# A change to a kernel

A Trainium2 kernel in Tile for eight cores. Each change is traced through the code before it is run; then its result is given, and at the end why.

## The inputs

From the reference program:

~~~python
D_MODEL = 2048
BATCH = 1
SEQ = 256
DEPTH = 1
CHUNK = 64
M_WIDTH = D_MODEL // 2
R_WIDTH = D_MODEL - M_WIDTH
M_HEADS = 4
M_HEAD_DIM = M_WIDTH // M_HEADS
R_BLOCKS = 8
R_BLOCK_DIM = R_WIDTH // R_BLOCKS
CONV_WIDTH = 4
LRU_C = 8.0
N_GROUPS = 4
EXPERTS_PER_GROUP = 8
N_EXPERTS = N_GROUPS * EXPERTS_PER_GROUP
TOP_K = 2
D_EXPERT = D_MODEL // 4
MOE_BLOCK = 128
EPS = 1e-6
IN_SPLITS = [M_WIDTH, M_WIDTH, M_WIDTH, M_WIDTH, M_HEADS, M_HEADS, R_WIDTH, R_WIDTH]
IN_WIDTH = sum(IN_SPLITS)
kernel_name = 'hybrid_mlstm_rglru_hmoe_block'
_first_inputs = setup_float32
_narrow_inputs = setup_float32
~~~

The reference program's inputs, by name, type and shape, before any split over the cores:

~~~text
x: bfloat16 [1, 256, 2048]
c: bfloat16 [1, 2048]
w_ada: bfloat16 [1, 2048, 12288]
b_ada: bfloat16 [1, 12288]
w_in: bfloat16 [1, 2048, 6152]
b_gates: bfloat16 [1, 8]
conv_qk: bfloat16 [1, 4, 2048]
mh_norm_g: bfloat16 [1, 1024]
lru_conv_w: bfloat16 [1, 4, 1024]
lru_conv_b: bfloat16 [1, 1024]
w_lru_a: bfloat16 [1, 8, 128, 128]
b_lru_a: bfloat16 [1, 1024]
w_lru_x: bfloat16 [1, 8, 128, 128]
b_lru_x: bfloat16 [1, 1024]
lru_lambda: bfloat16 [1, 1024]
lru_norm_g: bfloat16 [1, 1024]
w_out: bfloat16 [1, 2048, 2048]
w_group: bfloat16 [1, 2048, 4]
b_group: bfloat16 [1, 4]
w_router: bfloat16 [1, 2048, 32]
b_router: bfloat16 [1, 32]
w_e_gate: bfloat16 [1, 32, 2048, 512]
w_e_up: bfloat16 [1, 32, 2048, 512]
w_e_down: bfloat16 [1, 32, 512, 2048]
final_g: bfloat16 [2048]
~~~

## The kernel

This version passes the check below. Parts that the changes do not touch are left out, as marked.

~~~python
import numpy as np
from contextlib import ExitStack
from concourse import bass, mybir
BF = mybir.dt.bfloat16
F32 = mybir.dt.float32
I32 = mybir.dt.int32
OP = mybir.AluOpType
AF = mybir.ActivationFunctionType
AX = mybir.AxisListType
A4 = ("core_a", "core_b")
A8 = ("core_a", "core_b", "hbm")
ALL = [list(range(8))]
EPS = 1e-6
LN64 = 4.1588830833596715
def input_shard_spec():
    return {
        "mh_norm_g": (None, A4),
        "lru_conv_w": (None, None, A4),
        "lru_conv_b": (None, A4),
        "b_lru_a": (None, A4),
        "b_lru_x": (None, A4),
        "lru_lambda": (None, A4),
# ... lines 23 to 30 left out
def kernel(tc, ins, outs):
    nc = tc.nc
    V, S, G, T, Y = nc.vector, nc.scalar, nc.gpsimd, nc.tensor, nc.sync
    NU = 7
    tab = np.zeros((8, 140), np.float32)
    for r in range(8):
        tab[r, r] = 1.0
# ... lines 38 to 40 left out
        tab[r, 84:108] = 1.0
        tab[r, 108:116] = 128.0
    sel_tab = nc.inline_tensor(tab)
    pid = nc.partition_id()
    h4 = pid // 2
    par = pid % 2
    with tc.sbuf_pool(name="cst", bufs=1) as cst, tc.sbuf_pool(name="wring", bufs=11) as wring, \
            tc.sbuf_pool(name="big", bufs=3) as big, tc.sbuf_pool(name="sm", bufs=2) as sm, \
            tc.psum_pool(name="pa", bufs=4) as pa, tc.psum_pool(name="pb", bufs=4) as pb:
        def bank(pool=pb):
            return pool.tile([128, 512], F32, name="bank")
        def wtile():
            return wring.tile([128, 4096], BF, name="w")
        def bigt(dt=BF):
            return big.tile([128, 4096], BF, name="bigt")
        ag1 = cst.tile([128, 8, 4], F32, name="ag1")
        agh = cst.tile([128, 8, 38], F32, name="agh")
        yall = cst.tile([128, 8, 2, 256], BF, name="yall")
        x1all = cst.tile([128, 8, 2, 256], BF, name="x1all")
        lgall = cst.tile([128, 8, 2, 37], F32, name="lgall")
        rs = yall
        fin = x1all
        fss = cst.tile([128, 8, 2], F32, name="fss")
        stream = []
        def dep(inst, other, sync=False):
            tc.add_manual_dep(inst.ins, other.ins.name, mybir.DependencyInfo(mybir.DependencyClass.Sync if sync else mybir.DependencyClass.NoSync, mybir.DependencyReason.DATA), reason="order")
        def bulk1(out, in_, **kw):
            d = Y.dma_start(out=out, in_=in_, **kw)
            if len(stream) >= 4:
                dep(d, stream[-4], True)
            stream.append(d)
        def bulk(out, in_, split, **kw):
            for q in range(4):
                if split == 1 and out.shape[1] == 2:
                    o, i = out[:, q // 2, (q % 2) * 1024:(q % 2 + 1) * 1024], in_[:, q // 2, (q % 2) * 1024:(q % 2 + 1) * 1024]
                else:
                    w = out.shape[1] // 4
                    o, i = out[:, q * w:(q + 1) * w], in_[:, q * w:(q + 1) * w]
                bulk1(o, i, **kw)
        def table(name, after):
            p = S.preload_act_table_set(name)
            if after is not None:
                dep(p, after)
            return p
        cT = cst.tile([128, 16], BF, name="cT")
        Y.dma_start(out=cT[:], in_=ins["c"][0].rearrange("(p a) -> p a", a=16))
        prow = cst.tile([14, 256], BF, name="prow")
        cq = ins["conv_qk"][0].rearrange("j (g c) -> j g c", g=2)
        Y.dma_start(out=prow[0:4, :], in_=cq[:, 0, bass.ds(h4 * 256, 256)])
        x_sb = big.tile([128, 2, 2048], BF, name="bigt")
# ... lines 91 to 93 left out
        idf = cst.tile([128, 128], F32, name="idf")
        G.memset(idf[:], 0.0)
        G.affine_select(out=idf[:], in_=idf[:], compare_op=OP.not_equal, fill=1.0, base=0, pattern=[[-1, 128]], channel_multiplier=1)
        brow = cst.tile([6, 256], BF, name="brow")
        G.dma_start(out=brow[:], in_=ins["b_ada"][0].rearrange("(s r c) -> s r c", s=6, r=8)[:, bass.ds(pid, 1), :].rearrange("s r c -> s (r c)"))
        G.dma_start(out=prow[4:8, :], in_=cq[:, 1, bass.ds(h4 * 256, 256)])
        for i, n in enumerate(["mh_norm_g", "lru_conv_b", "b_lru_a", "b_lru_x", "lru_lambda", "lru_norm_g"]):
            G.dma_start(out=prow[8 + i:9 + i, :], in_=ins[n][:])
        G.dma_start(out=prow[0:4, :], in_=ins["lru_conv_w"][0], cond=par > 0)
        wav = ins["w_ada"][0].rearrange("(p a) (s r c) -> p a s r c", p=128, s=6, r=8)
        wada = {}
        def load_ada(s):
            t = wtile()
            v = t[:].rearrange("p (a c) -> p a c", c=256)
            bulk(v, wav[:, :, s, bass.ds(pid, 1), :].rearrange("p a r c -> p a (r c)"), 8)
            wada[s] = v
        load_ada(1)
        load_ada(0)
        wr = cst.tile([128, 2, 36], BF, name="wr")
        bg = cst.tile([1, 8], BF, name="bg")
        brt = cst.tile([1, 36], BF, name="brt")
        fgb = cst.tile([128, 256], BF, name="fgb")
        wlr = cst.tile([128, 2, 2, 128], BF, name="wlr")
        oh = cst.tile([128, 140], F32, name="oh")
        xsh = cst.tile([128, 2, 256], BF, name="xsh")
        wiv = ins["w_in"][0].rearrange("(a p) c -> p a c", p=128)
        c0 = par * 4104
        def load_in(c, cond=None):
            t = wtile()
            v = t[:].rearrange("p (a c) -> p a c", c=256)
            kw = {} if cond is None else dict(cond=cond)
            bulk(v, wiv[:, :, bass.ds(c, 256)], 8, **kw)
            return v
# ... lines 127 to 129 left out
        wg = cst.tile([128, 16, 8], BF, name="wg")
        Y.dma_start(out=wg[:], in_=wiv[:, :, 4096:4104])
        G.dma_start(out=oh[:], in_=sel_tab[bass.ds(pid, 1), :].rearrange("o c -> (o c)").partition_broadcast(128))
        G.dma_start(out=bg[:], in_=ins["b_gates"][:])
# ... lines 134 to 138 left out
        G.dma_start(out=wr[:, :, 0:4], in_=ins["w_group"][0].rearrange("(i p) c -> p i c", p=128))
        G.dma_start(out=wr[:, :, 4:36], in_=ins["w_router"][0].rearrange("(i p) c -> p i c", p=128))
        G.dma_start(out=brt[:, 0:4], in_=ins["b_group"][:])
        G.dma_start(out=brt[:, 4:36], in_=ins["b_router"][:])
# ... lines 143 to 150 left out
        wex0 = []
        for k, n_ in enumerate(("w_e_gate", "w_e_up", "w_e_down")):
# ... lines 153 to 159 left out
        idb = cst.tile([128, 128], BF, name="idb")
        V.tensor_copy(idb[:], idf[:])
        onef = cst.tile([128, 128], F32, name="onef")
        V.memset(onef[:], 1.0)
        oneb = cst.tile([128, 256], BF, name="oneb")
        V.memset(oneb[:], 1.0)
        e6 = cst.tile([6, 6, 2], BF, name="e6")
        V.memset(e6[:], 0.0)
        V.tensor_copy(e6[:, :, 0], idf[0:6, 0:6])
        upf = cst.tile([128, 128], F32, name="upf")
        G.affine_select(out=upf[:], in_=onef[:], compare_op=OP.is_ge, fill=0.0, base=0, pattern=[[1, 128]], channel_multiplier=-1)
        sub = cst.tile([128, 128], BF, name="sub")
        G.affine_select(out=sub[:], in_=oneb[:, 0:128], compare_op=OP.is_gt, fill=0.0, base=0, pattern=[[1, 128]], channel_multiplier=-1)
        neg = cst.tile([128, 128], F32, name="neg")
        V.tensor_scalar(neg[:], upf[:], -1e30, 1e30, OP.mult, OP.add)
        e32 = cst.tile([128, 16, 128], BF, name="e32")
        e16 = cst.tile([128, 16], BF, name="e16")
        V.memset(e16[:], 0.0)
        V.tensor_tensor(e16[0:32, :], idf[0:32, 0:16], idf[0:32, 16:32], OP.add)
        G.tensor_copy(e32[:], e16[:].unsqueeze(2).broadcast_to([128, 16, 128]))
        iot = cst.tile([128, 256], BF, name="iot")
        G.iota(iot[:], pattern=[[1, 256]], base=1, channel_multiplier=0, allow_small_or_imprecise_dtypes=True)
        epst = cst.tile([128, 3], F32, name="epst")
# ... lines 183 to 185 left out
        eps = epst[:, 0:1]
        def rsq(out, ssum, scale, tb=None):
            i = S.activation(out, ssum, AF.Ln, bias=eps, scale=scale)
            if tb is not None:
                dep(i, tb)
            return S.activation(out, out, AF.Exp, scale=-0.5)
        with tc.collective(replica_groups=ALL, sems=11, shared_outs=[ag1[:], agh[:], yall[:], x1all[:], lgall[:], fss[:]]) as cc:
            ct = sm.tile([128, 16], F32, name="ct")
# ... lines 194 to 197 left out
            cs = sm.tile([128, 16], F32, name="cs")
            V.tensor_tensor(cs[:], ct[:], cT[:], OP.mult)
            chl = cst.tile([128, 16, 2], BF, name="chl")
            V.tensor_copy(chl[:, :, 0], cs[:])
            V.tensor_tensor(chl[:, :, 1], cs[:], chl[:, :, 0], OP.subtract)
            mod = cst.tile([128, 6, 2], F32, name="mod")
            def adaln(segs, after=None):
                p = bank()
                pv = p[:, 0:24].rearrange("p (s i k) -> p s i k", s=6, i=2)
# ... lines 207 to 216 left out
            ss = cst.tile([128, 3], F32, name="ss")
            rst = cst.tile([128, 2], F32, name="rst")
            sq = big.tile([128, 2, 2048], BF, name="bigt")
# ... lines 220 to 248 left out
            my1 = cst.tile([128, 4], F32, name="my1")
# ... lines 250 to 254 left out
            pc = cst.tile([128, 2, 14], F32, name="pc")
# ... lines 256 to 266 left out
            dg = mx.tile([128, 2, 2, 4, 128], BF, name="dg")
# ... lines 268 to 271 left out
            rawA = mx.tile([128, 2, 259], BF, name="rawA")
            rawB = mx.tile([128, 2, 259], BF, name="rawB")
# ... lines 274 to 284 left out
            ls = cst.tile([128, 2], F32, name="ls")
            lab = sm.tile([128, 2], F32, name="lab")
# ... lines 287 to 291 left out
            dep(lamf, lasth)
            def inproj(w, raw, after, mid=None):
                ps = [bank(pa), bank(pa)]
                for a in range(16):
# ... lines 296 to 304 left out
                return m
            def conv(k, raw, p, after=None):
                for i in range(2):
                    for j in range(4):
                        m = T.matmul(p[:, i * 256:(i + 1) * 256], dg[:, k, i, j, :], raw[:, i, j:j + 256], start=(j == 0), stop=(j == 3))
                        if after is not None:
                            dep(m, after)
                            after = None
                return m
# ... lines 314 to 321 left out
            ysend = cst.tile([128, 2, 256], BF, name="ysend")
            gm = mx.tile([128, 2, 2, 4], F32, name="gm")
            V.tensor_tensor(gm[:].rearrange("p t k c -> p (t k) c"), gp[:, 0:16].rearrange("p (t c) -> p t c", c=4),
                            oh[:, 32:36].unsqueeze(1).broadcast_to([128, 4, 4]), OP.mult)
            gif = mx.tile([128, 2, 2], F32, name="gif")
            V.tensor_reduce(gif[:].rearrange("p t k -> p (t k)"), gm[:].rearrange("p t k c -> p (t k) c"), AX.X, OP.add)
            ig, fg = gif[:, :, 0], gif[:, :, 1]
            lf = mx.tile([128, 2], F32, name="lf")
            ab = mx.tile([128, 2], F32, name="ab")
# ... lines 331 to 336 left out
            lfb = mx.tile([128, 2, 128], F32, name="lfb")
            for t in range(2):
                V.tensor_scalar(lfb[:, t], onef[:], lf[:, t:t + 1], None, OP.mult)
            fp = bank()
            def cums(after):
                dep(T.matmul(fp[:, 0:1], upf[:], lf[:, 0:1], start=True, stop=True), after)
                T.matmul(fp[:, 1:2], onef[:], lf[:, 0:1], start=True, stop=False)
                T.matmul(fp[:, 1:2], upf[:], lf[:, 1:2], start=False, stop=True)
                T.matmul(fp[:, 256:384], lfb[:, 0], upf[:], start=True, stop=True)
                T.matmul(fp[:, 384:512], lfb[:, 0], onef[:], start=True, stop=False)
                return T.matmul(fp[:, 384:512], lfb[:, 1], upf[:], start=False, stop=True)
            m = inproj(wB, rawB, m, cums)
            xr = mx.tile([128, 2, 256], F32, name="xr")
            xrb = mx.tile([128, 2, 256], BF, name="xrb")
# ... lines 351 to 353 left out
            ac = mx.tile([128, 2], F32, name="ac")
            V.tensor_tensor(ac[:], ig, fp[:, 0:2], OP.subtract)
            acb = mx.tile([128, 2], F32, name="acb")
            V.tensor_scalar(acb[:], ac[:], -LN64, None, OP.add)
            dgA = mx.tile([128, 2, 128], F32, name="dgA")
            for t in range(2):
                V.tensor_scalar(dgA[:, t], idf[:], ac[:, t:t + 1], None, OP.mult)
            wrf = cst.tile([128, 2, 36], F32, name="wrf")
            G.tensor_copy(wrf[:], wr[:])
            b8 = cst.tile([1, 36], F32, name="b8")
            G.tensor_scalar(b8[:], brt[:], 0.125, None, OP.mult)
            with tc.If(evn) as cnd:
# ... lines 366 to 368 left out
                zer = mx.tile([128, 256], F32, name="zer")
                V.memset(zer[:], 0.0)
                M = mx.tile([128, 256], F32, name="M")
                V.tensor_tensor_scan(M[:], ap[:, 0:256], zer[:], 0.0, OP.max, OP.max)
                X = mx.tile([128, 3, 128], F32, name="X")
# ... lines 374 to 376 left out
                E = mx.tile([128, 3, 128], F32, name="E")
                dep(S.activation(E[:, 0:2], X[:, 0:2], AF.Exp, bias=acb[:, 0:1], scale=-1.0), tb)
                S.activation(E[:, 2], X[:, 2], AF.Exp, bias=acb[:, 1:2], scale=-1.0)
                emb = mx.tile([128, 256], F32, name="emb")
# ... lines 381 to 385 left out
                for k, p in enumerate((cvA, cvB)):
                    th = mx.tile([128, 512], F32, name=f"th{k}")
                    lastk = S.activation(th[:], p[:], AF.Tanh, scale=0.5)
                    dep(lastk, tb)
                    qt = mx.tile([128, 2, 256], BF, name=f"qk{k}")
# ... lines 391 to 393 left out
                va = mx.tile([128, 2, 256], BF, name="va")
# ... lines 395 to 408 left out
                P = mx.tile([128, 3, 128], BF, name="P")
                V.tensor_tensor(P[:].rearrange("p a c -> p (a c)"), sp[:, 0:384], E[:].rearrange("p a c -> p (a c)"), OP.mult)
                og = mx.tile([128, 2, 256], F32, name="og")
                gh = mx.tile([128, 2], F32, name="gh")
                V.tensor_scalar(gh[:], pc[:, :, 8], 0.5, None, OP.mult)
                def oproj(i, lo, hi, p, after):
                    for a in range(lo, hi):
                        m = T.matmul(p[:, 0:256], wD[:, a, i * 128:(i + 1) * 128], hnT[:, a], start=(a == 0), stop=(a == 15))
                        if after is not None:
                            dep(m, after)
                            after = None
                    return m
# ... lines 421 to 426 left out
                den = mx.tile([128, 256], F32, name="den")
                d2 = mx.tile([128, 256], BF, name="d2")
# ... lines 429 to 434 left out
                nsq = mx.tile([128, 2, 256], BF, name="nsq")
# ... lines 436 to 449 left out
                ng = mx.tile([128, 2, 256], F32, name="nog")
# ... lines 451 to 463 left out
            with cnd.Else():
                hb = mx.tile([128, 2, 2], F32, name="hb")
# ... lines 466 to 468 left out
                for k in range(2):
                    p = bank()
                    tt = mx.tile([128, 2, 256], F32, name=f"tg{k}")
# ... lines 472 to 478 left out
                aa = mx.tile([128, 2, 256], F32, name="og")
# ... lines 480 to 482 left out
                ge = mx.tile([128, 2, 256], F32, name="th0")
                gq = mx.tile([128, 2, 256], F32, name="th1")
                V.scalar_tensor_tensor(gq[:], gr, 0.044715, gr, OP.mult, OP.mult)
                V.scalar_tensor_tensor(gq[:], gq[:], 1.0, gr, OP.add, OP.mult)
                tl_ = mx.tile([128, 2, 256], F32, name="tl")
# ... lines 488 to 504 left out
                ysq = mx.tile([128, 2, 256], BF, name="nsq")
                sp = bank()
                rr = mx.tile([128, 2, 256], F32, name="nog")
# ... lines 508 to 518 left out
            lt = lts.enter_context(tc.sbuf_pool(name="lt", bufs=2, reuse_waits="tile"))
            inc = cc.remote_dma_broadcast_einops(yall[:], ysend[:], remote_sem=cc.sems[1], repeat="R p i c -> S p R i c")
            lastT = adaln([3])
            payh = cst.tile([128, 38], F32, name="payh")
            shb = lt.tile([128, 2, 128], F32, name="shb2", bufs=1)
# ... lines 524 to 533 left out
            sc2 = cst.tile([128, 2], F32, name="sc2")
            V.tensor_scalar(sc2[:], mod[:, 4, :], 1.0, None, OP.add)
            wsc = cst.tile([128, 2, 36], F32, name="wsc")
# ... lines 537 to 539 left out
            xshT = cst.tile([128, 2, 256], F32, name="xshT")
# ... lines 541 to 553 left out
            x1T = cst.tile([128, 2, 256], F32, name="x1T")
            x1b = cst.tile([128, 2, 256], BF, name="x1b")
            sqT = lt.tile([128, 2, 256], F32, name="sqT", bufs=1)
            xsT = lt.tile([128, 2, 256], BF, name="xsT", bufs=1)
            pay = cst.tile([128, 2, 37], F32, name="pay")
# ... lines 559 to 594 left out
            rot = [0]
            def nxt():
                rot[0] += 1
                return P8[5 + rot[0] % 3]
            cc.wait_inc(cc.sems[2], inch, acquire=[agh[:]])
            lb = lt.tile([128, 36], F32, name="lb", bufs=1)
            V.tensor_reduce(lb[:], agh[:, :, 2:38].rearrange("p r c -> p c r"), AX.X, OP.add)
            cc.wait_inc(cc.sems[4], incl, acquire=[lgall[:]])
            lg = lt.tile([128, 2, 37], F32, name="lg", bufs=1)
            V.tensor_reduce(lg[:].rearrange("p t c -> p (t c)"), lgall[:].rearrange("p r t c -> p (t c) r"), AX.X, OP.add)
            r2 = cst.tile([128, 2], F32, name="r2")
            rsq(r2[:], lg[:, :, 36], 1.0 / 2048, tbr)
            L = lt.tile([128, 2, 36], F32, name="L", bufs=1)
            for t in range(2):
                V.scalar_tensor_tensor(L[:, t], lg[:, t, 0:36], r2[:, t:t + 1], lb[:], OP.mult, OP.add)
            gx = lt.tile([128, 2], F32, name="gx", bufs=1)
            V.tensor_reduce(gx[:], L[:, :, 0:4], AX.X, OP.max)
            ge = lt.tile([128, 2, 4], F32, name="gexp", bufs=1)
            V.tensor_tensor(ge[:], L[:, :, 0:4], gx[:].unsqueeze(2).broadcast_to([128, 2, 4]), OP.subtract)
            pen = lt.tile([128, 2, 4], F32, name="pen", bufs=1)
            V.tensor_scalar(pen[:], ge[:], 0.0, -1e30, OP.is_lt, OP.mult)
            S.activation(ge[:], ge[:], AF.Exp)
            Lm = lt.tile([128, 2, 4, 8], F32, name="Lm", bufs=1)
            for t in range(2):
                V.tensor_tensor(Lm[:, t], L[:, t, 4:36].rearrange("p (g e) -> p g e", g=4), pen[:, t].unsqueeze(2).broadcast_to([128, 4, 8]), OP.add)
            m8 = lt.tile([128, 2, 8], F32, name="m8", bufs=1)
            for t in range(2):
                V.max(m8[:, t], Lm[:, t].rearrange("p g e -> p (g e)"))
            sel = lt.tile([128, 2, 32], F32, name="sel", bufs=1)
            selb = lt.tile([128, 2, 32], BF, name="selb", bufs=1)
# ... lines 625 to 633 left out
            psel = lt.tile([128, 2, 32], F32, name="psel", bufs=1)
            V.scalar_tensor_tensor(psel[:].rearrange("p t e -> p (t e)"), pp[:, 0:64], 1.0, sel[:].rearrange("p t e -> p (t e)"), OP.add, OP.mult)
            ps_ = lt.tile([128, 2, NU + 1], F32, name="ps_", bufs=1)
            ws = lt.tile([128, 2, NU + 1], F32, name="ws", bufs=1)
            t8 = lt.tile([128, 2, 8], F32, name="t8", bufs=1)
# ... lines 639 to 641 left out
            Sel = lt.tile([128, NU + 1, 2, 128], BF, name="Sel", bufs=1)
            Wsl = lt.tile([128, NU + 1, 2, 128], BF, name="Wsl", bufs=1)
            def select(j, after=None):
                for t in range(2):
                    i = V.tensor_scalar(Sel[:, j, t], iot[:, 0:128], ps_[:, t, j:j + 1], r2[:, t:t + 1], OP.is_equal, OP.mult)
                    if after is not None:
                        dep(i, after)
                return i
            lsel = select(0)
            cnt = lt.tile([128, 32], F32, name="cnt", bufs=1)
            dep(V.tensor_copy(cnt[:], pp[:, 64:96]), lsel)
            big_ = lt.tile([128, 32], F32, name="big_", bufs=1)
            V.tensor_scalar(big_[:], cnt[:], 128.0, None, OP.is_gt)
            ne = lt.tile([128, 32], F32, name="ne", bufs=1)
            V.scalar_tensor_tensor(ne[:], cnt[:], 0.0, oh[:, 76:108], OP.is_gt, OP.mult)
            V.tensor_tensor(ne[:], ne[:], big_[:], OP.add)
            cum = lt.tile([128, 32], F32, name="cum", bufs=1)
            V.tensor_tensor_scan(cum[:], onef[:, 0:32], ne[:], 0.0, OP.mult, OP.add)
            beg = lt.tile([128, 32], F32, name="beg", bufs=1)
            V.tensor_tensor(beg[:], cum[:], ne[:], OP.subtract)
            q1 = oh[:, 36:36 + NU].unsqueeze(2).broadcast_to([128, NU, 32])
            def perU(a, p=128):
                return a.unsqueeze(1).broadcast_to([p, NU, 32])
            U = lt.tile([128, NU, 32], F32, name="U", bufs=1)
            kk = lt.tile([128, NU, 32], F32, name="kk", bufs=1)
# ... lines 667 to 669 left out
            fi = lt.tile([1, 16], F32, name="fi", bufs=1)
            ci = cst.tile([1, 16], I32, name="ci")
            ti = lt.tile([1, NU, 32], F32, name="ti", bufs=1)
# ... lines 673 to 675 left out
            V.tensor_copy(ci[:, 8:16], fi[:, 8:16])
            V.tensor_scalar(kk[:], kk[:], 1.0, 128.0, OP.subtract, OP.mult)
            V.tensor_tensor(kk[:], kk[:], perU(oh[:, 108:140]), OP.add)
            V.tensor_tensor(kk[:], kk[:], U[:], OP.mult)
            off = lt.tile([128, NU], F32, name="off", bufs=1)
            V.tensor_reduce(off[:], kk[:], AX.X, OP.add)
            tj = lt.tile([1, NU, 32], F32, name="tj", bufs=1)
            V.tensor_tensor(tj[:], U[0:1], perU(cnt[0:1, :], 1), OP.mult)
            V.tensor_reduce(fi[:, 1:1 + NU], tj[:], AX.X, OP.add)
            V.tensor_tensor(fi[:, 1:1 + NU], fi[:, 1:1 + NU], off[0:1, :], OP.subtract)
            tk = lt.tile([1, 8], F32, name="tk", bufs=1)
            V.tensor_tensor(tk[:], cnt[0:1, 0:8], oh[0:1, 0:8], OP.mult)
            V.tensor_reduce(fi[:, 0:1], tk[:], AX.X, OP.add)
            V.tensor_scalar(fi[:, 0:1 + NU], fi[:, 0:1 + NU], 64.0, 128.0, OP.max, OP.min)
            ci2 = cst.tile([1, 16], I32, name="ci2")
            lci2 = V.tensor_copy(ci2[:, 0:1 + NU], fi[:, 0:1 + NU])
            wexu = []
            nuY = Y.value_load(ci[0:1, 15:16], min_val=0, max_val=NU)
            for u in range(NU):
                eid = Y.value_load(ci[0:1, 8 + u:9 + u], min_val=0, max_val=31)
                tl = []
                for k, n_ in enumerate(("w_e_gate", "w_e_up", "w_e_down")):
                    src = ins[n_][0][bass.ds(eid, 1)].rearrange("r a b -> (r a) b")
                    t = wtile()
                    if k < 2:
                        v = t[:].rearrange("p (a f) -> p a f", f=256)
                        bulk(v, src.rearrange("(a p) f -> p a f", p=128)[:, :, bass.ds(par * 256, 256)], 8, cond=nuY > u)
                    else:
                        v = t[:].rearrange("p (a f) -> p a f", f=2048)
                        bulk(v, src.rearrange("(h a p) f -> p h a f", p=128, a=2)[:, bass.ds(par, 1)].rearrange("p h a f -> p (h a) f"), 1, cond=nuY > u)
                    tl.append(v)
                wexu.append(tl)
            nm = lt.tile([128, 2], F32, name="nm", bufs=1)
            V.tensor_scalar(nm[:], m8[:, :, 0], -1.0, None, OP.mult)
            Pe = lt.tile([128, 2, 32], F32, name="Pe", bufs=1)
            es = lt.tile([128, 2], F32, name="es", bufs=1)
            gs = lt.tile([128, 2], F32, name="gs", bufs=1)
# ... lines 713 to 719 left out
            for t in range(2):
                V.tensor_scalar(Pe[:, t], Pe[:, t], es[:, t:t + 1], None, OP.mult)
            cc.wait_inc(cc.sems[3], inc, acquire=[x1all[:]])
            ahl = lt.tile([128, 2, 16], BF, name="ahl", bufs=1)
            av = agh[:, :, 0:2]
            V.tensor_copy(ahl[:, 0].rearrange("p (r i) -> p r i", i=2), av)
            V.tensor_tensor(ahl[:, 1].rearrange("p (r i) -> p r i", i=2), av, ahl[:, 0].rearrange("p (r i) -> p r i", i=2), OP.subtract)
            ptr = nxt()
            T.transpose(ptr[:].bitcast(BF)[0:32, 0:128], ahl[:].rearrange("p h a -> p (h a)"), idb[:])
            sh2T = lt.tile([128, 128], BF, name="sh2T", bufs=1)
            G.memset(sh2T[:], 0.0)
            V.tensor_copy(sh2T[0:32, :], ptr[:].bitcast(BF)[0:32, 0:128])
            acc = lt.tile([128, 2, 2048], BF, name="acc", bufs=1)
            ylast = lt.tile([128, 2048], BF, name="ylast", bufs=1)
            pcl = lt.tile([128, 2, 128], BF, name="pcl", bufs=1)
            regs = {}
            def shape_of(j):
                cv = T.value_load(ci2[0:1, j:j + 1], min_val=64, max_val=128)
                rg = T.shape_register(3 + j % 2)
                regs[j] = (rg, T.move_shape([rg], [[(1, cv)]]))
            def dmm(j, o, l, rr_, **kw):
                if j < 0:
                    return T.matmul(o, l, rr_, **kw)
                rg, mv = regs[j]
                m = T.matmul(o.shape_from_register(rg), l, rr_.shape_from_register(rg), **kw)
                tc.add_manual_dep(m.ins, mv.ins.name, mybir.DependencyInfo(mybir.DependencyClass.NoSync, mybir.DependencyReason.DATA), reason="shape")
                return m
            def evict(o, p, c):
                if c % 2:
                    return V.tensor_copy(o, p[:])
                return S.copy(o, p[:])
            def gather(j):
                xg_t = bigt()
                xg = xg_t[:].rearrange("p (a c) -> p a c", c=256)[:, :, 0:128] if False else xg_t[:, 0:2048].rearrange("p (a c) -> p a c", c=128)
                for g in range(4):
                    p = P8[g % 3]
                    for k in range(4):
                        a = 4 * g + k
                        o = p[:, k * 128:(k + 1) * 128]
                        for t in range(2):
                            dmm(j or -1, o, x1all[:, a // 2, t, a % 2 * 128:(a % 2 + 1) * 128], Sel[:, j, t, :], start=(t == 0), stop=False)
                        dmm(j or -1, o, sh2T[:], e32[:, a, :], start=False, stop=True)
                    if g == 1 and j == 0:
                        shape_of(0)
                    evict(xg_t[:, g * 512:(g + 1) * 512], p, g)
                return xg
            def slotT(j, out):
                pt = nxt()
                for t in range(2):
                    T.transpose(pt[:].bitcast(BF)[:, t * 128:(t + 1) * 128], Wsl[:, j, t, :], idb[:])
                V.tensor_copy(out.rearrange("p t c -> p (t c)"), pt[:].bitcast(BF)[:, 0:256])
            def addacc(pc_, y):
                for c in range(4):
                    for t in range(2):
                        p = nxt()
                        o = acc[:, t, c * 512:(c + 1) * 512]
                        if t:
                            T.matmul(p[:], pc_[:, t, :], y[:, c * 512:(c + 1) * 512], start=True, stop=True)
                            V.tensor_tensor(o, o, p[:], OP.add)
                        else:
                            T.matmul(p[:], idb[:], o, start=True, stop=False)
                            T.matmul(p[:], pc_[:, t, :], y[:, c * 512:(c + 1) * 512], start=False, stop=True)
                            S.copy(o, p[:])
            def expert(j, wg_, nh, wd, prev):
                xg = gather(j)
                if prev:
                    addacc(pcl, ylast)
                hh = lt.tile([128, 4, 128], BF, name="hh")
                for ht in range(nh):
                    p = P8[3 + ht % 2]
                    for k in range(2):
                        for a in range(16):
                            dmm(j, p[:, k * 128:(k + 1) * 128], wg_(k, a)[:, ht * 128:(ht + 1) * 128], xg[:, a, :], start=(a == 0), stop=(a == 15))
                    si = lt.tile([128, 128], F32, name="si")
                    dep(S.activation(si[:], p[:, 0:128], AF.Silu), tbs)
                    V.tensor_tensor(hh[:, ht], si[:], p[:, 128:256], OP.mult)
                slotT(j, pcl[:])
                ps4 = P8[5:8] + P8[0:1]
                for ht in range(nh):
                    for c in range(4):
                        T.matmul(ps4[c][:], hh[:, ht, :], wd(ht)[:, c * 512:(c + 1) * 512], start=(ht == 0), stop=(ht == nh - 1))
                for c in range(4):
                    evict(ylast[:, c * 512:(c + 1) * 512], ps4[c], c)
            G.memset(acc[:], 0.0)
            for t in range(2):
                tm = lt.tile([128, NU, 32], F32, name="tm", bufs=2)
                dep(V.tensor_tensor(tm[:], U[:], perU(psel[:, t, :]), OP.mult), lci2)
                V.tensor_reduce(ps_[:, t, 1:1 + NU], tm[:], AX.X, OP.add)
                V.tensor_tensor(ps_[:, t, 1:1 + NU], ps_[:, t, 1:1 + NU], off[:], OP.subtract)
            for t in range(2):
                tw = lt.tile([128, NU, 32], F32, name="tm", bufs=2)
                V.tensor_tensor(tw[:], U[:], perU(Pe[:, t, :]), OP.mult)
                V.tensor_reduce(ws[:, t, 1:1 + NU], tw[:], AX.X, OP.add)
            V.tensor_tensor(t8[:], Pe[:, :, 0:8], oh8, OP.mult)
            V.tensor_reduce(ws[:, :, 0:1], t8[:], AX.X, OP.add)
            def wsel(j):
                for t in range(2):
                    V.tensor_scalar(Wsl[:, j, t], iot[:, 0:128], ps_[:, t, j:j + 1], ws[:, t, j:j + 1], OP.is_equal, OP.mult)
            wsel(0)
            for j in range(1, NU + 1):
                select(j)
                wsel(j)
            nact = nc.values_load(ci[0:1, 15:16], min_val=0, max_val=NU)
            expert(0, lambda k, a: wex0[2 * k + a // 8][:, a % 8], 4, lambda ht: wex0[4 + ht // 2][:, ht % 2], False)
            for u in range(NU):
                wu = wexu[u]
                with tc.If(nact > u):
                    shape_of(u + 1)
                    expert(u + 1, lambda k, a: wu[k][:, a], 2, lambda ht: wu[2][:, ht], True)
            snd_t = bigt()
            incr = []
            for t in range(2):
                ps4 = P8[1:5] if t == 0 else P8[5:8] + P8[0:1]
                for c in range(4):
                    p = ps4[c]
                    T.matmul(p[:], idb[:], acc[:, t, c * 512:(c + 1) * 512], start=True, stop=False)
                    T.matmul(p[:], pcl[:, t, :], ylast[:, c * 512:(c + 1) * 512], start=False, stop=True)
# ... lines 837 to 839 left out
            x1 = lt.tile([128, 2, 256], F32, name="x1", bufs=1)
            g2b = lt.tile([128, 256], F32, name="g2b", bufs=1)
# ... lines 842 to 847 left out
            for i in range(2):
                dgt = lt.tile([128, 128], F32, name="shb")
# ... lines 850 to 852 left out
            zb = cst.tile([128, 2, 256], BF, name="zb")
            zs = cst.tile([128, 2], F32, name="zs")
            ob = big.tile([128, 2, 2048], BF, name="bigt")
            ov = outs[0][0].rearrange("(t p) c -> p t c", p=128)
            incs = []
            for t in range(2):
# ... lines 859 to 862 left out
                z = lt.tile([128, 256], F32, name="z")
                V.tensor_tensor(z[:], p[:, 0:256], g2b[:], OP.mult)
                V.tensor_tensor(z[:], z[:], x1[:, t], OP.add)
                dmp = lt.tile([128, 256], F32, name="dmp")
# ... lines 867 to 871 left out
            for t in range(2):
                inc, inc2 = incs[t]
                cc.wait_inc(cc.sems[9 + t], inc2, acquire=[fss[:, :, t:t + 1]])
                fs = lt.tile([128, 1], F32, name="fs")
                V.tensor_reduce(fs[:], fss[:, :, t], AX.X, OP.add)
                fr = lt.tile([128, 1], F32, name="fr")
# ... lines 878 to 885 left out
~~~

## The check

Each version is built for the chip and then run in the instruction-level simulator with its race detector on. The run must end, and the outputs must be finite and agree with the reference within bounds. A version can fail by a data race, a semaphore race, a deadlock, NaN or inf, wrong values, a read of memory that it has not written, or a refusal by the build. The simulator fills memory that was never written with NaN and refuses most reads of bytes that still belong to an earlier tile. Tile gives a tile its slot at its first write; tiles of one tag take their slots in the order in which the code first writes them, while other ready work may be reordered; a deadlock over slots is found when the kernel is built.

## Change 1, to the kernel above

~~~diff
--- before.py
+++ after.py
@@ -31,15 +31,17 @@
 def kernel(tc, ins, outs):
     nc = tc.nc
     V, S, G, T, Y = nc.vector, nc.scalar, nc.gpsimd, nc.tensor, nc.sync
-    NU = 7
-    tab = np.zeros((8, 140), np.float32)
+    NU = 6
+    NF = 12
+    tab = np.zeros((8, 172), np.float32)
     for r in range(8):
         tab[r, r] = 1.0
         tab[r, 32 + r // 2] = 1.0
         tab[r, 36:36 + NU] = [4 * u + r // 2 + 1 for u in range(NU)]
         tab[r, 44:76] = range(32)
-        tab[r, 84:108] = 1.0
-        tab[r, 108:116] = 128.0
+        tab[r, 76 + NF:108] = 1.0
+        tab[r, 108:108 + NF] = 128.0
+        tab[r, 140 + 8 + r // 2] = 1.0
     sel_tab = nc.inline_tensor(tab)
     pid = nc.partition_id()
     h4 = pid // 2
@@ -114,7 +116,7 @@
         brt = cst.tile([1, 36], BF, name="brt")
         fgb = cst.tile([128, 256], BF, name="fgb")
         wlr = cst.tile([128, 2, 2, 128], BF, name="wlr")
-        oh = cst.tile([128, 140], F32, name="oh")
+        oh = cst.tile([128, 172], F32, name="oh")
         xsh = cst.tile([128, 2, 256], BF, name="xsh")
         wiv = ins["w_in"][0].rearrange("(a p) c -> p a c", p=128)
         c0 = par * 4104
@@ -157,6 +159,21 @@
                 v = t[:].rearrange("p (a f) -> p a f", a=n)
                 bulk(v, src[:, q * n:(q + 1) * n, :], n // 2)
                 wex0.append(v)
+        def load_half(e, cond=None):
+            kw = {} if cond is None else dict(cond=cond)
+            tl = []
+            for k, n_ in enumerate(("w_e_gate", "w_e_up", "w_e_down")):
+                src = ins[n_][0][bass.ds(e, 1)].rearrange("r a b -> (r a) b")
+                t = wtile()
+                if k < 2:
+                    v = t[:].rearrange("p (a f) -> p a f", f=256)
+                    bulk(v, src.rearrange("(a p) f -> p a f", p=128)[:, :, bass.ds(par * 256, 256)], 8, **kw)
+                else:
+                    v = t[:].rearrange("p (a f) -> p a f", f=2048)
+                    bulk(v, src.rearrange("(h a p) f -> p h a f", p=128, a=2)[:, bass.ds(par, 1)].rearrange("p h a f -> p (h a) f"), 1, **kw)
+                tl.append(v)
+            return tl
+        wex1 = load_half(h4 + 8)
         idb = cst.tile([128, 128], BF, name="idb")
         V.tensor_copy(idb[:], idf[:])
         onef = cst.tile([128, 128], F32, name="onef")
@@ -172,11 +189,6 @@
         G.affine_select(out=sub[:], in_=oneb[:, 0:128], compare_op=OP.is_gt, fill=0.0, base=0, pattern=[[1, 128]], channel_multiplier=-1)
         neg = cst.tile([128, 128], F32, name="neg")
         V.tensor_scalar(neg[:], upf[:], -1e30, 1e30, OP.mult, OP.add)
-        e32 = cst.tile([128, 16, 128], BF, name="e32")
-        e16 = cst.tile([128, 16], BF, name="e16")
-        V.memset(e16[:], 0.0)
-        V.tensor_tensor(e16[0:32, :], idf[0:32, 0:16], idf[0:32, 16:32], OP.add)
-        G.tensor_copy(e32[:], e16[:].unsqueeze(2).broadcast_to([128, 16, 128]))
         iot = cst.tile([128, 256], BF, name="iot")
         G.iota(iot[:], pattern=[[1, 256]], base=1, channel_multiplier=0, allow_small_or_imprecise_dtypes=True)
         epst = cst.tile([128, 3], F32, name="epst")
@@ -633,14 +645,14 @@
             T.matmul(pp[:, 64:96], oneb[:, 0:128], selb[:, 1], start=False, stop=True)
             psel = lt.tile([128, 2, 32], F32, name="psel", bufs=1)
             V.scalar_tensor_tensor(psel[:].rearrange("p t e -> p (t e)"), pp[:, 0:64], 1.0, sel[:].rearrange("p t e -> p (t e)"), OP.add, OP.mult)
-            ps_ = lt.tile([128, 2, NU + 1], F32, name="ps_", bufs=1)
-            ws = lt.tile([128, 2, NU + 1], F32, name="ws", bufs=1)
+            ps_ = lt.tile([128, 2, NU + 2], F32, name="ps_", bufs=1)
+            ws = lt.tile([128, 2, NU + 2], F32, name="ws", bufs=1)
             t8 = lt.tile([128, 2, 8], F32, name="t8", bufs=1)
             oh8 = oh[:, 0:8].unsqueeze(1).broadcast_to([128, 2, 8])
             V.tensor_tensor(t8[:], psel[:, :, 0:8], oh8, OP.mult)
             V.tensor_reduce(ps_[:, :, 0:1], t8[:], AX.X, OP.add)
-            Sel = lt.tile([128, NU + 1, 2, 128], BF, name="Sel", bufs=1)
-            Wsl = lt.tile([128, NU + 1, 2, 128], BF, name="Wsl", bufs=1)
+            Sel = lt.tile([128, NU + 2, 2, 128], BF, name="Sel", bufs=1)
+            Wsl = lt.tile([128, NU + 2, 2, 128], BF, name="Wsl", bufs=1)
             def select(j, after=None):
                 for t in range(2):
                     i = V.tensor_scalar(Sel[:, j, t], iot[:, 0:128], ps_[:, t, j:j + 1], r2[:, t:t + 1], OP.is_equal, OP.mult)
@@ -648,10 +660,23 @@
                         dep(i, after)
                 return i
             lsel = select(0)
+            t32 = lt.tile([128, 2, 32], F32, name="t32", bufs=1)
+            oh32 = oh[:, 140:172].unsqueeze(1).broadcast_to([128, 2, 32])
             cnt = lt.tile([128, 32], F32, name="cnt", bufs=1)
             dep(V.tensor_copy(cnt[:], pp[:, 64:96]), lsel)
+            fi = lt.tile([1, 16], F32, name="fi", bufs=1)
+            tk = lt.tile([1, 2, 32], F32, name="tk", bufs=1)
+            G.memset(fi[:], 0.0)
+            ohF = [oh[:, 0:32], oh[:, 140:172]]
+            for j in range(2):
+                V.tensor_tensor(tk[:, j], cnt[0:1], ohF[j][0:1], OP.mult)
+            V.tensor_reduce(fi[:, 0:2], tk[:], AX.X, OP.add)
+            V.tensor_scalar(fi[:, 0:2], fi[:, 0:2], 64.0, 128.0, OP.max, OP.min)
+            ci0 = cst.tile([1, 2], I32, name="ci0")
+            lci0 = V.tensor_copy(ci0[:], fi[:, 0:2])
             big_ = lt.tile([128, 32], F32, name="big_", bufs=1)
-            V.tensor_scalar(big_[:], cnt[:], 128.0, None, OP.is_gt)
+            i = V.tensor_scalar(big_[:], cnt[:], 128.0, None, OP.is_gt)
+            dep(i, lci0)
             ne = lt.tile([128, 32], F32, name="ne", bufs=1)
             V.scalar_tensor_tensor(ne[:], cnt[:], 0.0, oh[:, 76:108], OP.is_gt, OP.mult)
             V.tensor_tensor(ne[:], ne[:], big_[:], OP.add)
@@ -667,44 +692,30 @@
             V.tensor_tensor(U[:], perU(cum[:]), q1, OP.is_ge)
             V.tensor_tensor(kk[:], q1, perU(beg[:]), OP.subtract)
             V.scalar_tensor_tensor(U[:], kk[:], 0.0, U[:], OP.is_gt, OP.mult)
-            fi = lt.tile([1, 16], F32, name="fi", bufs=1)
             ci = cst.tile([1, 16], I32, name="ci")
             ti = lt.tile([1, NU, 32], F32, name="ti", bufs=1)
             V.tensor_tensor(ti[:], U[0:1], perU(oh[0:1, 44:76], 1), OP.mult)
             V.tensor_reduce(fi[:, 8:8 + NU], ti[:], AX.X, OP.add)
             V.tensor_reduce(fi[:, 15:16], U[0:1].rearrange("p u e -> p (u e)"), AX.X, OP.add)
-            V.tensor_copy(ci[:, 8:16], fi[:, 8:16])
-            V.tensor_scalar(kk[:], kk[:], 1.0, 128.0, OP.subtract, OP.mult)
+            lci = V.tensor_copy(ci[:, 8:16], fi[:, 8:16])
+            i = V.tensor_scalar(kk[:], kk[:], 1.0, 128.0, OP.subtract, OP.mult)
+            dep(i, lci)
             V.tensor_tensor(kk[:], kk[:], perU(oh[:, 108:140]), OP.add)
             V.tensor_tensor(kk[:], kk[:], U[:], OP.mult)
             off = lt.tile([128, NU], F32, name="off", bufs=1)
             V.tensor_reduce(off[:], kk[:], AX.X, OP.add)
             tj = lt.tile([1, NU, 32], F32, name="tj", bufs=1)
             V.tensor_tensor(tj[:], U[0:1], perU(cnt[0:1, :], 1), OP.mult)
-            V.tensor_reduce(fi[:, 1:1 + NU], tj[:], AX.X, OP.add)
-            V.tensor_tensor(fi[:, 1:1 + NU], fi[:, 1:1 + NU], off[0:1, :], OP.subtract)
-            tk = lt.tile([1, 8], F32, name="tk", bufs=1)
-            V.tensor_tensor(tk[:], cnt[0:1, 0:8], oh[0:1, 0:8], OP.mult)
-            V.tensor_reduce(fi[:, 0:1], tk[:], AX.X, OP.add)
-            V.tensor_scalar(fi[:, 0:1 + NU], fi[:, 0:1 + NU], 64.0, 128.0, OP.max, OP.min)
-            ci2 = cst.tile([1, 16], I32, name="ci2")
-            lci2 = V.tensor_copy(ci2[:, 0:1 + NU], fi[:, 0:1 + NU])
+            V.tensor_reduce(fi[:, 2:2 + NU], tj[:], AX.X, OP.add)
+            V.tensor_tensor(fi[:, 2:2 + NU], fi[:, 2:2 + NU], off[0:1, :], OP.subtract)
+            V.tensor_scalar(fi[:, 2:2 + NU], fi[:, 2:2 + NU], 64.0, 128.0, OP.max, OP.min)
+            ci2 = cst.tile([1, NU], I32, name="ci2")
+            lci2 = V.tensor_copy(ci2[:], fi[:, 2:2 + NU])
             wexu = []
             nuY = Y.value_load(ci[0:1, 15:16], min_val=0, max_val=NU)
             for u in range(NU):
                 eid = Y.value_load(ci[0:1, 8 + u:9 + u], min_val=0, max_val=31)
-                tl = []
-                for k, n_ in enumerate(("w_e_gate", "w_e_up", "w_e_down")):
-                    src = ins[n_][0][bass.ds(eid, 1)].rearrange("r a b -> (r a) b")
-                    t = wtile()
-                    if k < 2:
-                        v = t[:].rearrange("p (a f) -> p a f", f=256)
-                        bulk(v, src.rearrange("(a p) f -> p a f", p=128)[:, :, bass.ds(par * 256, 256)], 8, cond=nuY > u)
-                    else:
-                        v = t[:].rearrange("p (a f) -> p a f", f=2048)
-                        bulk(v, src.rearrange("(h a p) f -> p h a f", p=128, a=2)[:, bass.ds(par, 1)].rearrange("p h a f -> p (h a) f"), 1, cond=nuY > u)
-                    tl.append(v)
-                wexu.append(tl)
+                wexu.append(load_half(eid, nuY > u))
             nm = lt.tile([128, 2], F32, name="nm", bufs=1)
             V.tensor_scalar(nm[:], m8[:, :, 0], -1.0, None, OP.mult)
             Pe = lt.tile([128, 2, 32], F32, name="Pe", bufs=1)
@@ -720,21 +731,13 @@
             for t in range(2):
                 V.tensor_scalar(Pe[:, t], Pe[:, t], es[:, t:t + 1], None, OP.mult)
             cc.wait_inc(cc.sems[3], inc, acquire=[x1all[:]])
-            ahl = lt.tile([128, 2, 16], BF, name="ahl", bufs=1)
-            av = agh[:, :, 0:2]
-            V.tensor_copy(ahl[:, 0].rearrange("p (r i) -> p r i", i=2), av)
-            V.tensor_tensor(ahl[:, 1].rearrange("p (r i) -> p r i", i=2), av, ahl[:, 0].rearrange("p (r i) -> p r i", i=2), OP.subtract)
-            ptr = nxt()
-            T.transpose(ptr[:].bitcast(BF)[0:32, 0:128], ahl[:].rearrange("p h a -> p (h a)"), idb[:])
-            sh2T = lt.tile([128, 128], BF, name="sh2T", bufs=1)
-            G.memset(sh2T[:], 0.0)
-            V.tensor_copy(sh2T[0:32, :], ptr[:].bitcast(BF)[0:32, 0:128])
             acc = lt.tile([128, 2, 2048], BF, name="acc", bufs=1)
-            ylast = lt.tile([128, 2048], BF, name="ylast", bufs=1)
-            pcl = lt.tile([128, 2, 128], BF, name="pcl", bufs=1)
+            yl = lt.tile([128, 2, 2048], BF, name="yl", bufs=1)
+            pcl = lt.tile([128, 2, 2, 128], BF, name="pcl", bufs=1)
             regs = {}
             def shape_of(j):
-                cv = T.value_load(ci2[0:1, j:j + 1], min_val=64, max_val=128)
+                src = ci0[0:1, j:j + 1] if j < 2 else ci2[0:1, j - 2:j - 1]
+                cv = T.value_load(src, min_val=64, max_val=128)
                 rg = T.shape_register(3 + j % 2)
                 regs[j] = (rg, T.move_shape([rg], [[(1, cv)]]))
             def dmm(j, o, l, rr_, **kw):
@@ -750,40 +753,45 @@
                 return S.copy(o, p[:])
             def gather(j):
                 xg_t = bigt()
-                xg = xg_t[:].rearrange("p (a c) -> p a c", c=256)[:, :, 0:128] if False else xg_t[:, 0:2048].rearrange("p (a c) -> p a c", c=128)
+                xg = xg_t[:, 0:2048].rearrange("p (a c) -> p a c", c=128)
                 for g in range(4):
                     p = P8[g % 3]
                     for k in range(4):
                         a = 4 * g + k
-                        o = p[:, k * 128:(k + 1) * 128]
                         for t in range(2):
-                            dmm(j or -1, o, x1all[:, a // 2, t, a % 2 * 128:(a % 2 + 1) * 128], Sel[:, j, t, :], start=(t == 0), stop=False)
-                        dmm(j or -1, o, sh2T[:], e32[:, a, :], start=False, stop=True)
+                            dmm(j or -1, p[:, k * 128:(k + 1) * 128], x1all[:, a // 2, t, a % 2 * 128:(a % 2 + 1) * 128], Sel[:, j, t, :], start=(t == 0), stop=(t == 1))
                     if g == 1 and j == 0:
                         shape_of(0)
-                    evict(xg_t[:, g * 512:(g + 1) * 512], p, g)
-                return xg
+                        shape_of(1)
+                    bias = agh[:, 2 * g:2 * g + 2, 0:2]
+                    if g % 2 == 0:
+                        last = V.tensor_tensor(xg[:, 4 * g:4 * g + 4].rearrange("p (r i) c -> p r i c", i=2), p[:].rearrange("p (r i c) -> p r i c", i=2, c=128),
+                                               bias.unsqueeze(3).broadcast_to([128, 2, 2, 128]), OP.add)
+                    else:
+                        for k in range(4):
+                            S.activation(xg[:, 4 * g + k], p[:, k * 128:(k + 1) * 128], AF.Identity, bias=agh[:, 2 * g + k // 2, k % 2:k % 2 + 1])
+                return xg, last
             def slotT(j, out):
                 pt = nxt()
                 for t in range(2):
                     T.transpose(pt[:].bitcast(BF)[:, t * 128:(t + 1) * 128], Wsl[:, j, t, :], idb[:])
                 V.tensor_copy(out.rearrange("p t c -> p (t c)"), pt[:].bitcast(BF)[:, 0:256])
-            def addacc(pc_, y):
+            def addacc():
                 for c in range(4):
                     for t in range(2):
                         p = nxt()
                         o = acc[:, t, c * 512:(c + 1) * 512]
-                        if t:
-                            T.matmul(p[:], pc_[:, t, :], y[:, c * 512:(c + 1) * 512], start=True, stop=True)
-                            V.tensor_tensor(o, o, p[:], OP.add)
-                        else:
-                            T.matmul(p[:], idb[:], o, start=True, stop=False)
-                            T.matmul(p[:], pc_[:, t, :], y[:, c * 512:(c + 1) * 512], start=False, stop=True)
-                            S.copy(o, p[:])
-            def expert(j, wg_, nh, wd, prev):
-                xg = gather(j)
-                if prev:
-                    addacc(pcl, ylast)
+                        for b in range(2):
+                            T.matmul(p[:], pcl[:, b, t, :], yl[:, b, c * 512:(c + 1) * 512], start=(b == 0), stop=(b == 1))
+                        V.tensor_tensor(o, o, p[:], OP.add)
+                G.memset(pcl[:], 0.0)
+            def expert(j, wg_, nh, wd):
+                xg, last = gather(j)
+                if j >= 2 and j % 2 == 0:
+                    addacc()
+                if j + 1 < NU + 2:
+                    select(j + 1, last)
+                    wsel(j + 1)
                 hh = lt.tile([128, 4, 128], BF, name="hh")
                 for ht in range(nh):
                     p = P8[3 + ht % 2]
@@ -793,39 +801,44 @@
                     si = lt.tile([128, 128], F32, name="si")
                     dep(S.activation(si[:], p[:, 0:128], AF.Silu), tbs)
                     V.tensor_tensor(hh[:, ht], si[:], p[:, 128:256], OP.mult)
-                slotT(j, pcl[:])
+                slotT(j, pcl[:, j % 2])
                 ps4 = P8[5:8] + P8[0:1]
                 for ht in range(nh):
                     for c in range(4):
                         T.matmul(ps4[c][:], hh[:, ht, :], wd(ht)[:, c * 512:(c + 1) * 512], start=(ht == 0), stop=(ht == nh - 1))
                 for c in range(4):
-                    evict(ylast[:, c * 512:(c + 1) * 512], ps4[c], c)
+                    evict(yl[:, j % 2, c * 512:(c + 1) * 512], ps4[c], c)
+                return last
             G.memset(acc[:], 0.0)
-            for t in range(2):
-                tm = lt.tile([128, NU, 32], F32, name="tm", bufs=2)
-                dep(V.tensor_tensor(tm[:], U[:], perU(psel[:, t, :]), OP.mult), lci2)
-                V.tensor_reduce(ps_[:, t, 1:1 + NU], tm[:], AX.X, OP.add)
-                V.tensor_tensor(ps_[:, t, 1:1 + NU], ps_[:, t, 1:1 + NU], off[:], OP.subtract)
-            for t in range(2):
-                tw = lt.tile([128, NU, 32], F32, name="tm", bufs=2)
-                V.tensor_tensor(tw[:], U[:], perU(Pe[:, t, :]), OP.mult)
-                V.tensor_reduce(ws[:, t, 1:1 + NU], tw[:], AX.X, OP.add)
+            V.tensor_tensor(t32[:], psel[:], oh32, OP.mult)
+            V.tensor_reduce(ps_[:, :, 1:2], t32[:], AX.X, OP.add)
             V.tensor_tensor(t8[:], Pe[:, :, 0:8], oh8, OP.mult)
             V.tensor_reduce(ws[:, :, 0:1], t8[:], AX.X, OP.add)
+            V.tensor_tensor(t32[:], Pe[:], oh32, OP.mult)
+            V.tensor_reduce(ws[:, :, 1:2], t32[:], AX.X, OP.add)
             def wsel(j):
                 for t in range(2):
                     V.tensor_scalar(Wsl[:, j, t], iot[:, 0:128], ps_[:, t, j:j + 1], ws[:, t, j:j + 1], OP.is_equal, OP.mult)
             wsel(0)
-            for j in range(1, NU + 1):
-                select(j)
-                wsel(j)
             nact = nc.values_load(ci[0:1, 15:16], min_val=0, max_val=NU)
-            expert(0, lambda k, a: wex0[2 * k + a // 8][:, a % 8], 4, lambda ht: wex0[4 + ht // 2][:, ht % 2], False)
+            last = expert(0, lambda k, a: wex0[2 * k + a // 8][:, a % 8], 4, lambda ht: wex0[4 + ht // 2][:, ht % 2])
+            for t in range(2):
+                tm = lt.tile([128, NU, 32], F32, name="tm", bufs=2)
+                i = V.tensor_tensor(tm[:], U[:], perU(psel[:, t, :]), OP.mult)
+                dep(i, lci2)
+                dep(i, last)
+                V.tensor_reduce(ps_[:, t, 2:2 + NU], tm[:], AX.X, OP.add)
+                V.tensor_tensor(ps_[:, t, 2:2 + NU], ps_[:, t, 2:2 + NU], off[:], OP.subtract)
+            for t in range(2):
+                tw = lt.tile([128, NU, 32], F32, name="tm", bufs=2)
+                V.tensor_tensor(tw[:], U[:], perU(Pe[:, t, :]), OP.mult)
+                V.tensor_reduce(ws[:, t, 2:2 + NU], tw[:], AX.X, OP.add)
+            expert(1, lambda k, a: wex1[k][:, a], 2, lambda ht: wex1[2][:, ht])
             for u in range(NU):
                 wu = wexu[u]
                 with tc.If(nact > u):
-                    shape_of(u + 1)
-                    expert(u + 1, lambda k, a: wu[k][:, a], 2, lambda ht: wu[2][:, ht], True)
+                    shape_of(u + 2)
+                    expert(u + 2, lambda k, a: wu[k][:, a], 2, lambda ht: wu[2][:, ht])
             snd_t = bigt()
             incr = []
             for t in range(2):
@@ -833,7 +846,8 @@
                 for c in range(4):
                     p = ps4[c]
                     T.matmul(p[:], idb[:], acc[:, t, c * 512:(c + 1) * 512], start=True, stop=False)
-                    T.matmul(p[:], pcl[:, t, :], ylast[:, c * 512:(c + 1) * 512], start=False, stop=True)
+                    for b in range(2):
+                        T.matmul(p[:], pcl[:, b, t, :], yl[:, b, c * 512:(c + 1) * 512], start=False, stop=(b == 1))
                     evict(snd_t[:, t * 2048 + c * 512:t * 2048 + (c + 1) * 512], p, c)
                 incr.append(cc.remote_dma_broadcast_einops(rs[:, :, t, :], snd_t[:, t * 2048:(t + 1) * 2048], remote_sem=cc.sems[5 + t], rearrange="R p (S c) -> S p R c"))
             tbf = table("natural_log_exp_and_others", None)
~~~

### Trace

1. The hunks in order.
 a. `NU` 7→6, `NF = 12`, table 140→172 columns, new one-hot at `140 + 8 + r // 2`; `oh` follows.
 b. `load_half`, and `wex1 = load_half(h4 + 8)`: three "w" ring tiles after `wex0`.
 c. `e32`, `e16` removed.
 d. `ps_`, `ws`, `Sel`, `Wsl` have `NU + 2` columns.
 e. New `t32`; `fi`, `tk` moved up; `ci0` new; `ci2` has `NU` entries; order edges through `lci0`, `lci`.
 f. `wexu` goes through `load_half`.
 g. `ahl`, `sh2T` and the transpose removed; `yl`, `pcl` have two halves.
 h. `gather` adds the shift at eviction; `shape_of(1)` moves into `gather(0)`.
 i. `addacc` takes both halves and clears `pcl`; `expert` selects for j+1.
 j. Column 1 of `ps_`/`ws`, the later dynamic columns, `expert(1)` outside any If, the final send.

2. Table. Columns used: 0..7, 32..35, 36..41, 44..75, 88..107, 108..119, 148..151. None overlap. For core 5: full expert 5, half expert 8+2=10, and `h4 + 8` = 10 loads the same one. The DMA into `oh` copies the whole selected row, so 172 columns arrive.

3. Are 6 units enough? `q1` gives 4u + r//2 + 1, so 1..24 over the four pairs. Dynamic experts are 12..31, at most 20. An extra unit needs a count above 128; with 256 tokens and top 2 the counts sum to 512, so at most 3 experts have one. The total is at most 23. Columns 108..119 at 128.0 make an overflow unit of a fixed expert start at position 128. It closes.

4. `fi` and the counts. `G.memset(fi[:], 0.0)` writes all 16. Columns 0:2 get the fixed counts, 8:14 the ids, 15 the active count; column 14, no longer covered by `8:8 + NU`, is read by `V.tensor_copy(ci[:, 8:16], ...)` and holds the memset's zero. Columns 2:8 get the dynamic counts. `oh[:, 0:32]` for j=0 has zeros in 8..31, so `tk` is correct. Counts are clamped to 64..128, matching `min_val=64, max_val=128`. `shape_of(7)` reads `ci2[0:1, 5:6]`, the last entry. Good.

5. Could the ring "w" deadlock on 11 slots? Before: 6 of `wex0` and 21 of `wexu`, 27. Now 6+3+18 = 27, in the same order of use: `wex1` stands where `wexu[0]` stood. In effect, a load here waits on the tile 11 earlier. With `wex0` as tiles 0..5, `wex1` is 6..8 and needs tiles −5..−3, from the earlier phases, whose users do not need `wex1`. `wexu[0]`'s first tile 9 needs −2; tile 11 needs tile 0, released by `expert(0)`; tile 26 (last) needs tile 15, `wexu[2]`'s first, released by If(2). Each wait points to earlier work. The loads before `wex0` are partly left out, which does not alter this direction. No cycle appears.

6. Do the new order edges make a cycle? `lsel`→`cnt`→`lci0`→`big_`→…→`lci`→`kk`→`lci2`→`tm`, and `last` of `gather(0)`→`tm`. `last` needs `Sel[:, 0]`, `x1all` and `agh`, nothing from `tm`. `select(1, last)` needs `ps_` column 1, written before `expert(0)`. Forward edges only.

7. Is the shift the same value? Before, row a and row 16+a of `sh2T` gave the high and low part of `agh[:, r, i]` with a = 2r+i. Now for g=1, k=3: a=7, the bias is `agh[:, 3, 1:2]`, and 7 = 2·3+1. For g=2, `agh[:, 4:6, 0:2]` against a=8..11. It matches. `agh` was acquired by `cc.wait_inc(cc.sems[2], inch, acquire=[agh[:]])` before the gather and is not reused for a later receive, so both engines read settled bytes.

8. Operands. The Vector add reads one PSUM tensor and one SBUF tensor. Its bias pattern has free dims 2, 2, 128 with steps 38, 1, 0: three, and the Trainium skill's page on DVE scalar operands and state names the tensor-tensor layout as three 3-D patterns; its SBUF page keeps the partition count apart from the steps. It fits. `AF.Identity` takes a [128,1] fp32 bias; the skill's ScalarE page lists identity among the cheap functions in every table set, so an unordered position about `tbs` does no harm. GpSimd's new memsets touch SBUF only.

9. PSUM contents. In gather the group is now t=0 `start`, t=1 `stop`; the four column groups of a bank run one after another, so a later `start` clears only finished groups' bits. For j≥1 only cv columns are written; does eviction read unwritten bytes? j=0 goes through `j or -1` = −1 and writes all 512 columns of P8[0..2]. Later leftovers are finite, and `Wsl` is zero in slots without a token. P8[3..4] in the gate/up stage are used as before; what fills them first lies in left-out lines, and no changed line touches it. Eviction by Vector or Scalar against a matmul on the same bank is ordered by Tile's bank tracking.

10. Shape registers. j=0 uses 3, j=1 uses 4, both set in `gather(0)` at g=1, before any matmul with `regs[0]` or `regs[1]`. `shape_of(2)` rewrites 3 inside If(0), whose `addacc` reads `yl` of experts 0 and 1; the If is scheduled as one unit, hence after their matmuls. `shape_of(3)` rewrites 4 in If(1), which overwrites `yl[:, 1]`, so it follows `expert(1)`. Closed.

11. Two-half accumulation. j=0 and j=1 fill halves 0 and 1. With nact=0 the send adds both. With nact=1: j=2 runs `addacc` for both, `G.memset(pcl[:], 0.0)`, then writes half 0; half 1 has `pcl` zero and finite old `yl`, adding nothing. With nact=2: j=3 fills half 1. j=4 adds 2 and 3. With nact=6: j=6 adds 4 and 5, and the send adds 6 and 7. No contribution is lost or doubled. The memset follows PE's reads and precedes `slotT`'s copy, both tracked on `pcl`.

12. Moved selections. `expert(1)` calls `select(2)`; `ps_` and `ws` columns 2..7 are computed between `expert(0)` and `expert(1)`. The last is `select(7)` at j=6, stopped at j=7 by `j + 1 < NU + 2`. Inside If(u) `Sel[:, u + 3]` is written, read only under `nact > u + 1`, which implies If(u) ran. `wsel` is defined before the first `expert` call.

13. Space. cst: −4096−32+128+8−40 = −4032 bytes. lt: `yl` +4096, `pcl` +512, `t32` +256, `tk` +224, `ahl` −64, `sh2T` −256, six NU×32 buffers −768, `off` −4: +3996. Net about −36 bytes, so no growth worth a sum. `bigt` has eight gathers as before.

14. Nothing stays open in the printed lines. The riskiest new accesses are the shift read from `agh` at eviction and the `Sel` writes inside an If; the acquire of `agh` closes the first and the nesting of `nact > u` the second. The forecast is that the check passes; the remaining doubt lies in left-out users of removed names and the three-dim broadcast operand.

Verdict before the run: it passes the check (chance of passing: 85 in 100).

### Result

The version passed the check.

## Why change 1 passed

A near version read memory that it had not written, or went out of bounds:

~~~text
concourse.bass_interp.WorkerFailure: Worker process crashed during simulation: 1 (exit code 1), 2 (exit code 1), 3 (exit code 1), 4 (exit code 1), 5 (exit code 1), 6 (exit code 1), 7 (exit code 1)
Worker 1 raised RuntimeError: Attempt to read data for sbuf tensor fi_1179 (id: 138) accessed memory that's potentially conflicting with
- X_668 (line 385, id: 85)
(The other workers' errors are in this exception's `raised`, and on stderr.)
~~~

From that version to this one:

~~~diff
--- before.py
+++ after.py
@@ -667,4 +667,5 @@
             fi = lt.tile([1, 16], F32, name="fi", bufs=1)
             tk = lt.tile([1, 2, 32], F32, name="tk", bufs=1)
+            G.memset(fi[:], 0.0)
             ohF = [oh[:, 0:32], oh[:, 140:172]]
             for j in range(2):
~~~

The place where the near version broke is `fi`. Before the change `NU` was 7, so `V.tensor_reduce(fi[:, 8:8 + NU], ...)` filled columns 8 to 14 and the active count filled 15. With `NU` = 6 that reduce fills 8 to 13 only, yet `lci = V.tensor_copy(ci[:, 8:16], fi[:, 8:16])` still reads all eight. Column 14 has one writer left: the added `G.memset(fi[:], 0.0)`.

The near version differs by that one line. Its message says that a read of `fi` touched memory potentially conflicting with `X`, an earlier tile. The message gives no column or instruction. The printed lines leave only the copy: without the memset, column 14 is the one column of `fi` that nothing writes, and every other printed read of `fi` (0:2 and 2:8) follows a write of the same columns.

The deciding rule, from the stated check and the message, is that the simulator refuses most reads of bytes that still belong to an earlier tile, this one included. Column 14 of `ci` is used by no printed line: the ids are read from 8 to 13 and the count from 15. The refusal was therefore over a value that no printed line needs. The order holds as well, since the memset precedes the reduces in the code and Tile tracks the overlapping writes.

The trace in hindsight. The forecast was right. Step 4 decided it: it listed the columns, saw that 14 is "no longer covered by `8:8 + NU`" and named the memset's zero. The recount agrees on 23 units against 24, 27 ring tiles before and after, and −4032 + 3996 = −36 bytes. Step 14 ranked the `agh` and `Sel` accesses as riskiest, whereas the near run failed at `fi`. Step 9 left open what first fills P8[3..4] beyond the count's columns, and step 5 rested partly on loads left out before `wex0`. The pass settles both, the P8 reads for the tested inputs in the simulator and the ring when the kernel was built, along with the space and the three-dim broadcast operand; it is no proof of a run on the chip.

To carry over. When a change shrinks a loop constant, compare every slice written through that constant with reads whose bounds stay fixed. A column left between them needs a writer, or the read has to leave it out, even if its value is never used.
